# A change to a kernel

A Trainium2 kernel in raw Bass. Each change is traced through the code before it is run; then its result is given, and at the end why.

## The inputs

From the reference program:

~~~python
D_MODEL = 1024
BATCH = 1
SEQ = 512
DEPTH = 2
DEC_BATCH = 8
DEC_SEQ = 1
PAST_LEN = 4096
PAGE_SIZE = 128
N_EVEN = (DEPTH + 1) // 2
N_ODD = DEPTH // 2
POOL_WINDOWS = (2, 4, 8, 16)
POOL_GROUPS = len(POOL_WINDOWS)
POOL_WIDTH = D_MODEL // 2
POOL_GW = POOL_WIDTH // POOL_GROUPS
POOL_BUF = max(POOL_WINDOWS) - 1
MLSTM_HEADS = 4
MLSTM_WIDTH = D_MODEL // 2
MLSTM_HEAD_DIM = MLSTM_WIDTH // MLSTM_HEADS
MLSTM_CHUNK = 128
MIX_WIDTH = POOL_WIDTH + MLSTM_WIDTH
IN_AB = POOL_WIDTH + 4 * MLSTM_WIDTH + 2 * MLSTM_HEADS
S5_GROUP_WIDTH = 16
S5_GROUPS = D_MODEL // S5_GROUP_WIDTH
S5_STATE = 64
S5_CHUNK = 128
S5_DT_MIN = 1e-3
S5_DT_MAX = 1e-1
MOE_GROUPS = 4
MOE_EXPERTS_PER_GROUP = 8
MOE_EXPERTS = MOE_GROUPS * MOE_EXPERTS_PER_GROUP
MOE_TOP_K = 2
MOE_HIDDEN = 256
RMS_EPS = 1e-6
kernel_name = 'hybrid_pool_mlstm_s5_hmoe_step'
~~~

The reference program's inputs, by name, type and shape:

~~~text
x_prompt: float32 [1, 512, 1024]
x_sample: float32 [8, 1, 1024]
state_pool: float32 [1, 8, 15, 512]
state_mlstm_c: float32 [1, 8, 4, 128, 128]
state_mlstm_n: float32 [1, 8, 4, 128]
state_mlstm_m: float32 [1, 8, 4]
state_s5_re: float32 [1, 8, 64, 64]
state_s5_im: float32 [1, 8, 64, 64]
norm_mix: float32 [2, 1024]
norm_ffn: float32 [2, 1024]
norm_final: float32 [1024]
w_in_ab: float32 [1, 1024, 2568]
b_gates: float32 [1, 8]
pool_w: float32 [1, 4, 128, 128]
pool_scale: float32 [1, 512]
w_out_ab: float32 [1, 1024, 1024]
s5_lam_re: float32 [1, 64, 64]
s5_lam_im: float32 [1, 64, 64]
s5_log_step: float32 [1, 64]
s5_b_re: float32 [1, 64, 64, 16]
s5_b_im: float32 [1, 64, 64, 16]
s5_c_re: float32 [1, 64, 16, 64]
s5_c_im: float32 [1, 64, 16, 64]
s5_d: float32 [1, 1024]
w_glu: float32 [1, 1024, 2048]
moe_w_group: float32 [2, 1024, 4]
moe_b_group: float32 [2, 4]
moe_w_expert: float32 [2, 1024, 32]
moe_b_expert: float32 [2, 32]
moe_w_gate: float32 [2, 32, 1024, 256]
moe_w_up: float32 [2, 32, 1024, 256]
moe_w_down: float32 [2, 32, 256, 1024]
~~~

## The kernel

This version passes the check below. Parts that the changes do not touch are left out, as marked.

~~~python
from contextlib import ExitStack
from math import pi
import numpy as np
import concourse.bass as bass
from concourse import mybir
F32 = mybir.dt.float32
I32 = mybir.dt.int32
ALU = mybir.AluOpType
ACT = mybir.ActivationFunctionType
AX = mybir.AxisListType.X
P = 128
D = 1024
# ... lines 13 to 22 left out
PAIRS = GU // 2
CW = 16
L = P // CW
NCH = SEQ // L
# ... lines 27 to 29 left out
E = 32
CAP = 64
ROUNDS = -(-NT // CAP)
EP = E // 2
# ... lines 34 to 37 left out
KQ = 4 * CW
KZERO = (L - 1) * KQ
KROW = 2 * (KZERO + L * KQ)
CONST = {}
_at = 0
for _name, _n in [("ident", P), ("before", P), ("ones", P), ("causal", P), ("window", 4 * NS),
                  ("iota", P), ("reve", E), ("revg", 4), ("tokid", 10),
                  ("row", 10), ("ramp", 4 * CW), ("head", 4 * P), ("last", P), ("diag", CW)]:
# ... lines 46 to 48 left out
def constants():
# ... lines 50 to 69 left out
    t = np.arange(CW)
# ... lines 71 to 77 left out
    put("diag", (p[:, None] % CW == t[None, :]).astype(np.float32))
# ... lines 79 to 142 left out
def bass_hybrid_step(nc, T):
    ctx = ExitStack()
    with ctx:
        sems = {}
        def sem(name):
            if name not in sems:
                sems[name] = ctx.enter_context(nc.semaphore(name))
            return sems[name]
        arena = ctx.enter_context(nc.sbuf_tensor("arena", [P, ARENA], F32))
        idx_list = ctx.enter_context(nc.sbuf_tensor("idx_list", [P, EP], I32))
        idx_dest = ctx.enter_context(nc.sbuf_tensor("idx_dest", [P, EP], I32))
# ... lines 154 to 157 left out
        def place(at, *shape, parts=P, base=0):
            n = int(np.prod(shape))
            assert at + n <= ARENA
            a = arena[base:base + parts, at:at + n]
            if len(shape) == 2:
                a = a.rearrange("p (a b) -> p a b", a=shape[0])
            if len(shape) == 3:
                a = a.rearrange("p (a b c) -> p a b c", a=shape[0], b=shape[1])
            if len(shape) == 4:
                a = a.rearrange("p (a b c d) -> p a b c d", a=shape[0], b=shape[1], c=shape[2])
            return a
# ... lines 169 to 171 left out
        def spread(a, n):
            a = a.unsqueeze(len(a.shape))
            return a.broadcast_to(tuple(a.shape[:-1]) + (n,))
        def spread_mid(a, n):
            a = a.unsqueeze(1)
            return a.broadcast_to((a.shape[0], n) + tuple(a.shape[2:]))
        ident, before, ones, causal = const("ident"), const("before"), const("ones"), const("causal")
# ... lines 179 to 213 left out
        WL = small(EP)
        empty = small(EP)
        A = STAGE_AT
# ... lines 217 to 247 left out
        TU = [place(A + 34128 + 528 * b, 528) for b in range(2)]
# ... lines 249 to 255 left out
        qs = place(A + 1536, H, P, parts=NS)
        DB = place(A + 41524, NS * H)
        WGU = [[[place(A + 4096 * b, KC, 512) for b in range(2)]],
               [[place(A + at + 4096 * b, KC, 512) for b in range(2)] for at in (8192, 24736, 32928)]]
        WGU[1][0][1], WGU[1][1][0] = (place(A + at, KC, 512) for at in (24736, 12288))
        WD = [[[place(A + 8192 + 2048 * b, 4, 512) for b in range(2)]],
              [[place(A + at + 2048 * b, 4, 512) for b in range(2)] for at in (0, 20480, 16384)]]
        XG = [[place(A + at + D * b, D) for b in range(2)] for at in (12288, 4096)]
        XT = [place(A + at, KC, P) for at in (14336, 6144)]
        SIL = [[place(A + 15360 + P * b, P) for b in range(2)], [place(A + at, P) for at in (42400, 41120)]]
        ACTB = [[place(A + at + P * b, P) for b in range(2)] for at in (15616, 41248)]
        AT = [[place(A + at + P * b, P) for b in range(2)] for at in (15872, 41504)]
        OHR = [[place(A + 17536 + P * q, P) for q in range(10)],
               [place(A + 41120 + P * q, P) for q in range(10)]]
        OHR_AGAIN = [[place(A + 16128 + P * q, P) for q in range(10)],
                     [place(A + 7168 + P * q, P) for q in range(8)] + ACTB[1]]
        PICK = [place(A + at, 5, P) for at in (16768, 41760)]
        HELD = [place(A + at, 5, P) for at in (16128, 7168)]
        HELD_TMP = [place(A + at, P) for at in (16768, 7808)]
        HELD_BY = [place(A + at, 2, 2) for at in (16896, 7936)]
        YE = [[place(A + 17408 + D * b, D) for b in range(2)], [GB, place(A + 7168, D)]]
        YL = [place(A + at, 2, 512) for at in (18432, 7168)]
        YG = [[[place(A + at, D) for at in (D * t, late)] for t, late in enumerate((5120, 6144, 7168, 17408, 14336))],
              [[place(A + at + D * j, D) for j in range(2)] for at in (12288, 14336, 28832, 30880)]]
        YG[1].append([place(A + at, D) for at in (20480, 22528)])
        HB = [[place(A + at, D) for at in (27904, 28928, 31040)], [place(A + 22592, D), place(A + 23616, D), GB]]
        HTB = [[place(at + 1024 * b, KC, P) for b in range(2)] for at in (A + 25824, A + 16384)]
        CIN = [place(A + 20224 + 512 * n, PAIRS, CW) for n in range(2)]
        VR = [place(at, 2, L, CW) for at in (A + 21248, A + 19456)]
        VI = [place(at, 2, L, CW) for at in (A + 21504, A + 19712)]
        TURNED = [place(A + 21696 + 2048 * half, 2, PAIRS // 2, NCH) for half in range(2)]
        TMP = place(A + 25824, PAIRS // 2, NCH)
        turn_ = [place(A + 26848 + 32 * n, PAIRS) for n in range(27)]
        PARAMS = place(A + 26848 + 32 * 27, 5 * PAIRS)
        param_ = [PARAMS[:, PAIRS * n:PAIRS * n + PAIRS] for n in range(5)]
        UNIT = [(turn_[12 + 2 * k], turn_[13 + 2 * k]) for k in range(6)]
        S5_AT = A + 21760
        BBR, BBI = place(S5_AT, PAIRS, CW), place(S5_AT + 512, PAIRS, CW)
# ... lines 294 to 299 stand in the diff
        BTMP = [place(A + 30016 + 512 * n, PAIRS, CW) for n in range(2)]
        M = place(A + 24736, PAIRS, 2, P)
        GR, GI = place(A + 32928, PAIRS, L + 1, CW), place(A + 37536, PAIRS, L + 1, CW)
        HC = place(A + 32928, 5, D)
        HX = place(A, GU, TILES, CW)
        HS = place(A + 4096, D)
        JUNK = [place(A + 5120, D), place(A + 38048, D)]
        PAD = place(A + 12288, GU, 2 * CW, parts=XSROWS)
        U = place(A + 5120, GU, UC)
        HR, HI = place(A, PAIRS, SC), place(A + 2304, PAIRS, SC)
        HALF_AT = [A + 10240, A + 24736]
        TS, TC = ([place(at + n, PAIRS // 2, NCH) for at in HALF_AT] for n in (0, 1024))
        RRI = [place(at + 2048, 2, PAIRS // 2, NCH) for at in HALF_AT]
        YK = [place(at, L, 512) for at in HALF_AT]
        TURNS = [place(at, 2 * PAIRS // 2 * NCH) for at in HALF_AT]
        TMQ = [place(at, 2, 4, NCH) for at in (A + 4608, A + 18432)]
        SZ = place(scratch_at + 256, 2, PAIRS, NS)
        BD = [place(A + 19456 + 1024 * n, PAIRS, 2 * CW) for n in range(2)]
        R8 = [place(A + 19456 + 1024 * half, PAIRS // 2, NCH) for half in range(2)]
        KS = place(S5_AT, 2, L, KQ)
        H0R, H0I = place(S5_AT + 1664, PAIRS * NS), place(S5_AT + 1920, PAIRS * NS)
        SHR, SHI = (place(S5_AT + 2176 + 256 * n, PAIRS, NS) for n in range(2))
        SHT = place(scratch_at, PAIRS, NS)
        SKIP = place(A + 21504, KC, CW)
        HEND = place(A + 23296, 2, PAIRS)
        TT = [place(at, 2 * 4, L * KQ) for at in (A + 14336, A + 28832)]
        YT = place(A + 18432, KC, NT)
        WGL_HALVES = [place(at, KC // 2, D) for at in (A + 14336, A + 28832)]
        WGL = place(A + 32928, KC, D)
        SIG = [place(A + 5120 + 512 * b, 512) for b in range(2)]
        GT = [place(A + 6144 + 512 * b, 512) for b in range(2)]
        SUM = place(A + 7168, 2, 512, parts=NS)
        def y_views(q, b):
            out = YK[q // 4][0:SC, :, (q % 4) * P:(q % 4 + 1) * P]
            return (out.rearrange("p l (j b c) -> p b j l c", b=2, c=CW)[:, b],
                    slot("y", q)[0:SC, b, :].rearrange("p (j l c) -> p j l c", j=4, l=L))
        hd, yd, kp = T["hd"], (T["yd0"], T["yd1"]), T["kp"]
        sdk, sdq, sdd = T["sdk"], T["sdq"], T["sdd"]
# ... lines 338 to 340 left out
        def taps(eng, s, half):
            rows = kp.rearrange("(j c) (n w) -> c n j w", c=CW, n=2)
            at = KZERO - KQ * s
            eng.dma_start(TT[half][CW * s:CW * s + CW], rows[:, half, :, at:at + L * KQ]
                          ).then_inc(sem(f"taps_in_{half}"), 16)
        def taps_of_group(pr, b):
            return TT[pr // 16][:, 2 * (pr % 4) + b].rearrange("p (l q c) -> p q l c", l=L, q=4)[:, pr % 16 // 4]
# ... lines 348 to 351 left out
        def first_slots(step, g, l, k):
# ... lines 353 to 355 left out
            scale = rstd[0:n, t:t + 1].unsqueeze(1).broadcast_to((n, 2, 2))
            step(g.tensor_tensor(by, ohp[0:n, t, :, 0:2], scale, ALU.mult))
            for j in range(2):
                hot = OHR[l][5 * j + t][0:n].rearrange("p (e s) -> p e s", e=2)
                out = (HELD[l][0:n, k], HELD_TMP[l][0:n])[j].rearrange("p (e s) -> p e s", e=2)
                step(g.tensor_tensor(out, hot, spread(by[:, j], CAP), ALU.mult))
            return g.tensor_tensor(HELD[l][0:n, k], HELD[l][0:n, k], HELD_TMP[l][0:n], ALU.add)
        def by_group(a):
            return a.rearrange("p (g c) -> p g c", c=CW)
# ... lines 365 to 397 left out
        def _(sp):
# ... lines 399 to 423 left out
            for n in range(10):
# ... lines 425 to 443 left out
                if n in (5, 7):
                    width = 2 * NT * D // P // 10
                    zeros = KZ.rearrange("p k n -> p (k n)")[:, 0:width].unsqueeze(1).broadcast_to((P, 10, width))
# ... lines 447 to 480 left out
            def load_gate_up(l, e, i, s):
                sp.dma_start(WGU[l][i][s], T["w_gu"][l][bass.ds(e, 1)].rearrange("e p k n -> p (e k) n")
                             ).then_inc(sem(f"wgu_in_{l}_{i}_{s}"), 16)
            def load_down(l, p, i, b):
                sp.dma_start(WD[l][i][b], T["w_down"][l][b][bass.ds(p, 1)].rearrange("j p k n -> p (j k) n")
                             ).then_inc(sem(f"wd_in_{l}_{i if l else b}"), 16)
            def experts(l):
                def turns(r):
# ... lines 489 to 496 left out
                    if not isinstance(r, int):
# ... lines 498 to 501 left out
                    if l == 0 or not isinstance(r, int):
# ... lines 503 to 507 left out
                    if l == 0:
                        with sp.Fori(0, EP - 1) as p:
                            pair(p, 0)
                    else:
                        with sp.Fori(0, 4) as k:
                            for i in range(3):
                                pair(3 * k + i, i)
                        pair(12, 0)
                turns(0)
                if l == 0:
                    sp.wait_ge(sem(f"gu_done_{l}"), E)
                    sp.wait_ge(sem(f"xt_done_{l}"), E + 4)
                sp.wait_ge(sem(f"y_out_{l}_1"), 112)
                sp.wait_ge(sem(f"y_out_{l}_0"), 128)
                for k, t in enumerate(combined_order(l)):
                    for j in range(2):
                        at = NT * j + P * t
                        load(YG[l][t][j][0:ROWS[t]], yd[l][at:at + ROWS[t]], f"tile_in_{t}")
                    if l and k == 0:
                        load(GB, T["norms"][4], "norm_in")
                sp.wait_ge(sem("most_ready"), l + 1)
                n = sp.value_load(most[0:1, l:l + 1], min_val=0, max_val=NT)
                with sp.If(n > CAP):
                    with sp.Fori(1, ROUNDS) as r:
                        with sp.If(n > r * CAP):
                            turns(r)
                    if l:
                        sp.wait_ge(sem(f"rounds_done_{l}"), 1)
                        load(GB, T["norms"][4], "norm_in")
                    sp.wait_ge(sem(f"rounds_done_{l}"), 14)
            sp.wait_ge(sem("x_mixed"), 1)
            for n in range(2):
                load(CIN[n], T["s5_cb"][n], "s5_in")
            experts(0)
            sp.wait_ge(sem("turns_out"), 48)
            sp.wait_ge(sem("down_done_0"), E)
            def load_turns(half):
                load(TURNS[half], T["turns"].rearrange("p (h n) -> h p n", h=2)[half], f"turns_in_{half}")
            load_turns(0)
            sp.wait_ge(sem("kz_out"), 48)
            sp.wait_ge(sem("v_ready"), EP)
            load(H0R, T["s5_h0r"], "s5_in")
            load(H0I, T["s5_h0i"], "s5_in")
            sp.wait_ge(sem("taps_ready"), 1)
            sp.dma_start(kv[:, :, KZERO:KROW // 2], KS.rearrange("p n l w -> p n (l w)")).then_inc(sem("taps_out"), 16)
            sp.wait_ge(sem("taps_out"), 16)
            sp.wait_ge(sem("h_2"), 5)
            for s in range(L // 2):
                taps(sp, s, 0)
            ring.wait_full(sp, "zs", 1)
            load_turns(1)
            for s in range(L // 2, L):
                taps(sp, s, 0)
            ring.wait_full(sp, "zs", 7)
            for s in range(L // 2):
                taps(sp, s, 1)
            sp.wait_ge(sem("ends_ready"), 4)
            sp.dma_start(T["s5_p"], HEND).then_inc(sem("stored"), 16)
            sp.dma_start(T["s5_sr"], SHR).then_inc(sem("stored"), 16)
            sp.dma_start(T["s5_si"], SHI).then_inc(sem("stored"), 16)
            ring.wait_full(sp, "y", 3)
            load(WGL_HALVES[0], T["w_glu"][0][:, 0:4], "w_in_0")
            ring.wait_full(sp, "y", 7)
            load(WGL_HALVES[1], T["w_glu"][0][:, 4:8], "w_in_1")
            load(WGL, T["w_glu"][1], "w_out_in")
            ring.wait_full(sp, "yT", KC - 1)
            for s in range(2):
                load_gate_up(1, s, 0, s)
            for b in range(2):
                load_down(1, 0, 0, b)
            ring.wait_full(sp, "gl", 0, TILES)
            for s in range(2):
                load_gate_up(1, 2 + s, 1, s)
            sp.wait_ge(sem("routed"), routed(1, "main", 4))
            for s in range(2):
                load_gate_up(1, 4 + s, 2, s)
            sp.wait_ge(sem("routed"), routed(1, "lg", 4))
            for b in range(2):
                load_down(1, 2, 2, b)
            sp.wait_ge(sem("h_out"), 160)
            for b in range(2):
                load_down(1, 1, 1, b)
# ... lines 590 to 598 left out
        def _(pe):
# ... lines 600 to 607 left out
            pe.sem_inc(sem("m_turned"), 2)
# ... lines 609 to 742 left out
            def router(l, x, tokens_of, w, w_ready):
                emitted = [0]
                def done(mm, *job):
# ... lines 746 to 750 left out
                def main(k, *between):
# ... lines 752 to 757 left out
                    if i == TILES:
                        if l == 0:
                            pe.wait_ge(sem("mlstm_parts"), 4)
                        done(sample_product(o, x, lambda kc: w[:, kc]), "main", k)
# ... lines 762 to 772 left out
                    done(mm, "main", k)
                def transpose(k):
# ... lines 775 to 785 left out
                    done(mm, "tr", k)
                def logits(k):
# ... lines 788 to 797 left out
                    done(mm, "lg", k)
                def position(k):
# ... lines 800 to 808 left out
                    if k != 1:
                        done(mm, "pos", k)
# ... lines 811 to 852 left out
                done(pe.matmul(total_slot(l), ones, both, start=True, stop=True), "total", 0)
# ... lines 854 to 865 left out
            def experts(l):
                def turns(r):
                    if not isinstance(r, int):
# ... lines 869 to 874 left out
                    if isinstance(r, int):
# ... lines 876 to 878 left out
                    pe.sem_inc(sem("marks"), 1)
# ... lines 880 to 885 left out
                    def loads(i):
                        return -(-(EP - i) // SLOTS[l])
# ... lines 888 to 900 left out
                    def pair(p, half, i, lap, follows=True):
# ... lines 902 to 911 left out
                        if isinstance(r, int) and not follows:
# ... lines 913 to 921 left out
                        if l == 0 and isinstance(r, int):
                            pe.wait_ge(sem("v_ready"), p + 1)
                            pe.wait_ge(sem("m_copied"), p + 1)
                            for j in range(2):
                                for ri in range(2):
                                    mm = pe.transpose(ps[:, 4 + j, P * (1 + ri):P * (2 + ri)],
                                                      (VR, VI)[ri][half][:, j].rearrange("p l c -> p (l c)"),
                                                      ident)
                            mm.then_inc(sem("m_turned"), 1)
                    if not isinstance(r, int):
                        for s in range(2):
                            tokens(0, 0, s)
                    if l == 0:
                        with pe.Fori(0, EP // 2 - 1) as k:
                            for half in range(2):
                                pair(2 * k + half, half, 0, 2 * k + half)
                        if isinstance(r, int):
                            pe.wait_ge(sem("most_ready"), l + 1)
                            most_rows = pe.value_load(most[0:1, l:l + 1], min_val=0, max_val=NT)
                        pair(EP - 2, 0, 0, EP - 2)
                        pair(EP - 1, 1, 0, EP - 1, follows=False)
                    else:
# ... lines 944 to 946 left out
                        if isinstance(r, int):
                            pe.wait_ge(sem("most_ready"), l + 1)
                            most_rows = pe.value_load(most[0:1, l:l + 1], min_val=0, max_val=NT)
                        for p in range(12, EP):
                            pair(p, p % 2, p % 3, p // 3, follows=p < EP - 1)
                    if isinstance(r, int):
# ... lines 953 to 1005 left out
            def tap_products(n):
                ring.wait_free(pe, "k", n)
                o = slot("k", n)[:, 0, :]
                for pb in range(4):
                    for pq in range(4):
                        pr = 16 * n + 4 * pb + pq
                        out = o[32 * pq:32 * pq + 32, pb * P:(pb + 1) * P]
                        pe.matmul(out, BD[0][:, pr], GR[:, pr, 0:L], start=True, stop=False)
                        mm = pe.matmul(out, BD[1][:, pr], GI[:, pr, 0:L], start=False, stop=True)
# ... lines 1015 to 1052 left out
            def from_states(pr):
                for h_, g_ in ((HR, GR), (HI, GI)):
                    for b, out in enumerate(outs_of(pr)):
                        half = slice(64 * b, 64 * b + 64)
                        mm = pe.matmul(out, h_[half, pr], g_[half, pr, 1:L + 1], start=False, stop=h_ is HI,
# ... lines 1058 to 1064 left out
            def turned(kc):
# ... lines 1066 to 1068 left out
                transposes(("yT", kc), [(o[:, l // 4, (l % 4) * SC:(l % 4 + 1) * SC],
                                         YK[kc // 4][0:SC, l, at:at + P]) for l in range(L)])
# ... lines 1071 to 1081 left out
            pe.wait_ge(sem("taps_in_0"), 16 * L)
# ... lines 1083 to 1094 left out
            pe.wait_ge(sem("taps_in_1"), 16 * L)
# ... lines 1096 to 1154 left out
        def cmul(tt, outr, outi, ar_, ai_, br_, bi_, x1, x2, sign=1):
            tt(x1, ai_, bi_, ALU.mult)
            tt(outr, ar_, br_, ALU.mult)
            tt(outr, outr, x1, ALU.subtract if sign > 0 else ALU.add)
            tt(x2, ar_, bi_, ALU.mult)
            tt(outi, ai_, br_, ALU.mult)
            tt(outi, outi, x2, ALU.add if sign > 0 else ALU.subtract)
        mag8, lbr, lbi, qr_, qi_, t1, t2 = sp_[:7]
        par_mag8, par_lbr, par_lbi, par_qr, par_qi = param_
        def phases(tt, half, m):
            def unit(a):
                return spread(a[:, PAIRS // 2 * half:PAIRS // 2 * (half + 1)], m)
# ... lines 1167 to 1173 left out
        def _(act):
# ... lines 1175 to 1210 left out
            for n in range(4):
# ... lines 1212 to 1215 left out
                for b in range(2):
                    step(a.copy(in_time(UE[:, n, CW:CW + SEQ], b),
                                src[:, b, 0:2 * P].rearrange("p (i m) -> p i m", i=2)))
                give(act, a.copy(us[:, n], src[:, 1, 2 * P:2 * P + NS]), "z", n)
                if n == 0:
                    act.wait_ge(sem("s5_by_pool"), 1)
                    step(a.activation(par_mag8, turn_a, ACT.Exp, scale=float(L)))
# ... lines 1223 to 1256 left out
            def make_bd(q, step):
                act.wait_ge(sem("s5_by_pool"), 2)
                step(a.copy(BD[q], before[:, 0:1].unsqueeze(1).broadcast_to((P, PAIRS, 2 * CW))))
                for g2 in range(2):
                    ins = a.copy(BD[q][64 * g2:64 * g2 + 64, :, CW * g2:CW * g2 + CW],
                                 (BBR, BBI)[q][64 * g2:64 * g2 + 64])
# ... lines 1263 to 1265 left out
            def clear_pad(step):
                step(a.copy(PAD.rearrange("p g c -> p (g c)"),
                            before[0:XSROWS, 0:1].broadcast_to((XSROWS, 2 * D))))
            def fill_pad(step):
                rows_ = by_group(HS[0:NS])
                step(a.copy(PAD[0:NS, :, CW:2 * CW], rows_))
                a.copy(PAD[XSROWS - NS:XSROWS, :, 0:CW], rows_).then_inc(sem("pad_ready"), 1)
# ... lines 1273 to 1317 left out
                    step(a.activation(warm, ident[:, 0:1], ACT.Sqrt))
                look_at(4)
                tile_root(act, n, ORDER[4], 4)
                normal(4)
                act.wait_ge(sem("softmax_args"), l + 1)
                step(a.activation(gexp, gexp, ACT.Exp))
                a.activation(dexp, dexp, ACT.Exp).then_inc(sem("softmax_exps"), 1)
                for b in range(2):
                    act.wait_ge(sem("first_rows"), 2 * l + b + 1)
                    a.copy(XG[l][0][:, 512 * b:512 * b + 512], main_slot(l, 0)[:, b, :]).then_inc(sem("first_copied"), 1)
            def experts(l):
                def turns(r):
                    if isinstance(r, int):
                        step(a.activation(warm, ident[:, 0:1], ACT.Silu))
                    act.sem_inc(sem("marks"), 1)
                    def pair(p, last=False):
                        n = 2 * p + E * r
                        for s in range(2):
                            act.wait_ge(sem(f"gu_done_{l}"), n + s + 1)
                            act.wait_ge(sem(f"act_ready_{l}"), n + 2)
                            a.activation(SIL[l][s], ps[:, 2 + s, 0:P], ACT.Silu).then_inc(sem(f"silu_{l}"), 1)
                        if last:
                            act.wait_ge(sem("picks_by_pe"), 6 * l + 1)
                            step(a.copy(PICK[l][:, 0:4].rearrange("p t n -> p (t n)"), ps[:, 0, :]))
                            a.copy(PICK[l][:, 4], pick_slot(4)).then_inc(sem("picks_by_act"), 1)
                            act.wait_ge(sem(f"y_out_{l}_1"), 112)
                            act.wait_ge(sem(f"down_done_{l}"), E)
                            a.activation(YL[l][:, 1], ps[:, 7, :], ACT.Copy, scale=WL[:, EP - 1:EP]
                                         ).then_inc(sem("picks_by_act"), 1)
                    with act.Fori(0, EP - 1) as p:
                        pair(p)
                    if isinstance(r, int):
                        act.wait_ge(sem("most_ready"), l + 1)
                        most_rows = act.value_load(most[0:1, l:l + 1], min_val=0, max_val=NT)
                    pair(EP - 1, isinstance(r, int))
                    act.sem_inc(sem("marks"), 1)
                    if isinstance(r, int):
                        return most_rows
# ... lines 1356 to 1361 stand in the diff
                        make_bd(q, step)
                    clear_pad(step)
                for k, t in enumerate(combined_order(l)):
                    act.wait_ge(sem(f"combined_{l}"), k + 1)
                    tile_squares(act, 2 * l + 2, t, JUNK[l], k)
                    tile_root(act, 2 * l + 2, t, k)
                if l == 0:
                    act.wait_ge(sem("h_2"), 4)
                    fill_pad(step)
                with act.If(n > CAP):
                    with act.Fori(1, ROUNDS) as r:
                        with act.If(n > r * CAP):
                            turns(r)
                    act.wait_ge(sem(f"rounds_done_{l}"), 1)
                    for t in range(5):
                        a.activation(JUNK[l], X[:, t, :], ACT.Square, accum_out=ss[:, t:t + 1]
                                     ).then_inc(sem(f"rounds_done_{l}"), 1)
                        act.wait_ge(sem(f"rounds_done_{l}"), t + 2)
                    act.wait_ge(sem(f"rounds_done_{l}"), 7)
                    a.activation(root, var, ACT.Sqrt).then_inc(sem(f"rounds_done_{l}"), 1)
                    act.wait_ge(sem(f"rounds_done_{l}"), 14)
                    if l == 0:
                        done = [14]
                        def again(ins):
                            done[0] += 1
                            ins.then_inc(sem(f"rounds_done_{l}"), 1)
                            act.wait_ge(sem(f"rounds_done_{l}"), done[0])
                        clear_pad(again)
                        fill_pad(again)
            router(0, lambda k: None)
            experts(0)
            def taps_of(n):
                take(act, "k", n)
                give(act, a.copy(KS[:, n].rearrange("p l (q c) -> p q l c", q=4),
                                 slot("k", n)[:, 0, :].rearrange("p (q l c) -> p q l c", q=4, l=L)), "k", n)
            for n in range(2):
                taps_of(n)
            zeros = before[:, 0:1]
            def decays(half):
                step(a.copy(R8[half], spread(mag8[:, PAIRS // 2 * half:PAIRS // 2 * (half + 1)], NCH)))
                a.copy(R8[half][:, :, 0:1], zeros.unsqueeze(1).broadcast_to((P, PAIRS // 2, 1))
# ... lines 1403 to 1422 left out
            for s in range(L // 2, L):
# ... lines 1424 to 1465 left out
        def _(dve):
# ... lines 1467 to 1496 left out
            step(v.memset(UE[:, :, 0:CW], 0.0))
# ... lines 1498 to 1506 left out
            for l in range(2):
                tt(WR[l], WR[l], spread(GK[:, l], 36), ALU.mult)
# ... lines 1509 to 1522 left out
            stt(lf, lf, 0.0, tr_, ALU.min, ALU.subtract)
# ... lines 1524 to 1526 left out
            tt(ar[:, 0:SEQ], li[:, 0:SEQ], bc_[:, 0:SEQ], ALU.subtract)
# ... lines 1528 to 1534 left out
            stt(er[:, 0:SEQ], bc_[:, 0:SEQ], -1.0, mr[:, 0:SEQ], ALU.mult, ALU.subtract)
# ... lines 1536 to 1539 left out
            for g_ in range(4):
                w = 2.0 ** -(g_ + 1)
                tt(sos[:, g_], slot_flat("ws")[:, g_ * NS:(g_ + 1) * NS], us[:, g_], ALU.add)
                ins = v.scalar_tensor_tensor(DT[:, g_, SEQ:NT], sos[:, g_], w, us[:, g_], ALU.mult, ALU.subtract)
# ... lines 1544 to 1555 left out
            tt(SM[:, 4:8], SG[:, 0:4], SG[:, 4:8], ALU.subtract)
            tt(SM[:, 8:12], SM[:, 4:8], m0s, ALU.max)
            tt(SM[:, 0:4], m0s, SM[:, 8:12], ALU.subtract)
            tt(SM[:, 4:8], SM[:, 4:8], SM[:, 8:12], ALU.subtract)
# ... lines 1560 to 1581 left out
            for c in range(TILES):
# ... lines 1583 to 1604 left out
                if c == 0:
                    dve.wait_ge(sem("gate_exps"), 3)
                    tt(ks, ks, spread(SM[:, 4:8], P), ALU.mult)
                    tt(n0s, n0s, spread(SM[:, 0:4], P), ALU.mult)
# ... lines 1609 to 1616 left out
            tt(qs, sq, spread(sden[:, 4:8], P), ALU.mult)
# ... lines 1618 to 1660 left out
            def choose(l, k):
# ... lines 1662 to 1673 left out
                tt(me[0:n].rearrange("p (g k) -> p g k", g=4), el.rearrange("p (g k) -> p g k", g=4),
                   spread(gneg[0:n], 8), ALU.add)
# ... lines 1676 to 1687 left out
                tt(ids[0:n, t], ohp[0:n, t], spread(tokid, E), ALU.mult)
# ... lines 1689 to 1718 left out
            tt(CS, CS, spread(DB, P), ALU.mult)
            kb4 = KB.rearrange("p (n h) k -> p n h k", h=H)
            tt(kb4, kb4, spread(vs.rearrange("p h n -> p n h"), P), ALU.mult)
# ... lines 1722 to 1730 left out
            def router(l, produce):
# ... lines 1732 to 1760 left out
                tt(gexp, LG[:, :, 0:4], spread(gmax, 4), ALU.subtract)
                tt(dexp, m2, m1, ALU.subtract)
# ... lines 1763 to 1773 left out
                for j in range(2):
                    tt(ohw[:, :, j], ohp[:, :, j], spread(pw_[:, j], E), ALU.mult)
# ... lines 1776 to 1790 left out
            def tokens_out(l, n, b):
                dve.wait_ge(sem(f"xt_done_{l}"), n + b + 5)
                v.tensor_tensor(XT[l][:, 4 * b:4 * b + 4], ps[:, b, :].rearrange("p (k t) -> p k t", k=4),
                                spread(GK[:, l, 4 * b:4 * b + 4], P), ALU.mult).then_inc(sem(f"xt_ready_{l}"), 1)
# ... lines 1795 to 1797 left out
            def rows_of_lists(l, src, step):
                held, second = hit[:, 0, 0:EP], hit[:, 1, 0:EP]
                of_pairs(held, src, step)
                step(v.tensor_scalar(empty, held, 0.0, 65536.0, ALU.is_equal, ALU.mult))
                step(v.tensor_scalar(second, held, NT + 0.5, -float(NT), ALU.is_gt, ALU.mult))
                step(v.scalar_tensor_tensor(held, held, -1.0, empty, ALU.add, ALU.add))
                step(v.tensor_tensor(idx_list[:, :], held, second, ALU.add))
                return held, second
            def experts(l):
                def lists_again(r):
                    n = 26
                    def lstep(ins, k):
                        ins.then_inc(sem(f"list_steps_{l}"), 1)
                        dve.wait_ge(sem(f"list_steps_{l}"), n * r + k - n)
                    at = [17]
                    def nstep(ins):
                        at[0] += 1
                        lstep(ins, at[0])
                    for q in range(10):
                        v.tensor_scalar(OHR_AGAIN[l][q], const("iota"), RK.rearrange("p j t -> p (j t)")[:, q:q + 1],
                                        None, ALU.is_equal).then_inc(sem(f"list_steps_{l}"), 1)
                    dve.wait_ge(sem(f"list_steps_{l}"), n * r + 10 - n)
                    dve.sem_inc(sem(f"lists_{l}"), 1)
                    lstep(v.tensor_scalar(QR, RK, 0.0, None, ALU.is_ge), 11)
                    lstep(v.scalar_tensor_tensor(QR, RK, float(CAP), QR, ALU.is_lt, ALU.mult), 12)
                    lstep(v.tensor_scalar(CC, QR, -65536.0, 65536.0, ALU.mult, ALU.add), 13)
                    lstep(v.tensor_tensor(idx_back[:, :], const("row"), CC.rearrange("p j t -> p (j t)"), ALU.add), 14)
                    lstep(v.tensor_tensor(CC, CC, EID, ALU.add), 15)
                    lstep(v.tensor_tensor(CC, CC, RK, ALU.add), 16)
                    lstep(v.tensor_scalar(RK, RK, -float(CAP), None, ALU.add), 17)
                    dve.wait_ge(sem(f"list_done_{l}"), 2 * r + 1)
                    held, _ = rows_of_lists(l, ps[:, 0, 0:E], nstep)
                    dve.sem_inc(sem(f"lists_{l}"), 1)
                    nstep(v.tensor_copy(idx_dest[:, :], held))
                    dve.wait_ge(sem(f"list_done_{l}"), 2 * r + 2)
                    nstep(v.tensor_copy(WL[0:CAP], ps[0:CAP, 1, 0:E:2]))
                    nstep(v.tensor_copy(WL[CAP:P], ps[CAP:P, 1, 1:E:2]))
                    assert at[0] == n
                    dve.sem_inc(sem(f"lists_{l}"), 1)
# ... lines 1837 to 1844 stand in the diff
                                            ).then_inc(sem(f"act_ready_{l}"), 1)
                        for s in range(2):
                            dve.wait_ge(sem(f"at_done_{l}"), n + s + 1)
                            v.tensor_copy(AT[l][s], ps[:, 4 + s, 0:P]).then_inc(sem(f"at_ready_{l}"), 1)
                        if follows:
                            for b in range(2):
                                tokens_out(l, n + 2, b)
                        if last:
                            dve.wait_ge(sem(f"y_out_{l}_1"), 112)
                            dve.wait_ge(sem(f"down_done_{l}"), E - 1)
                            v.tensor_scalar(YL[l][:, 0], ps[:, 6, :], WL[:, EP - 1:EP], None, ALU.mult
                                            ).then_inc(sem(f"y_ready_{l}"), 2)
                        else:
                            if not (isinstance(k, int) and isinstance(r, int) and k + r == 0):
                                gone = 16 * k + 128 * r
                                if half and not isinstance(r, int):
                                    gone = gone - 16
                                dve.wait_ge(sem(f"y_out_{l}_{half}"), gone)
                            w = WL[:, bass.ds(p, 1)].broadcast_to((P, 512))
                            for b in range(2):
                                dve.wait_ge(sem(f"down_done_{l}"), n + b + 1)
                                v.tensor_tensor(YE[l][half][:, 512 * b:512 * b + 512], ps[:, 6 + b, :], w, ALU.mult
                                                ).then_inc(sem(f"y_ready_{l}"), 1)
                        if l == 0 and isinstance(r, int):
                            dve.wait_ge(sem("m_turned"), p + 3)
                            v.tensor_copy(M[:, bass.ds(2 * p, 2)].rearrange("p j r n -> p j (r n)"),
                                          ps[:, 4:6, P:3 * P]).then_inc(sem("m_copied"), 1)
                    if not isinstance(r, int):
                        for s in range(2):
                            tokens_out(l, E * r, s)
                    if isinstance(r, int):
                        ts(QR, RK, float(CAP), None, ALU.is_lt)
                        ts(CC, QR, -65536.0, 65536.0, ALU.mult, ALU.add)
                        tt(CC, CC, EID, ALU.add)
                        tt(CC, CC, RK, ALU.add)
                        for t in range(5):
                            ts(PICK[l][:, t], const("last"), CC[:, 0, t:t + 1], None, ALU.is_equal)
                            stt(PICK[l][:, t], const("last"), CC[:, 1, t:t + 1], PICK[l][:, t], ALU.is_equal, ALU.add)
# ... lines 1883 to 1889 left out
                    if isinstance(r, int):
# ... lines 1891 to 1893 left out
                    pair(E // 2 - 1, E // 4 - 1, 1, False, isinstance(r, int))
                    if isinstance(r, int):
# ... lines 1896 to 1934 left out
                    else:
                        dve.wait_ge(sem(f"more_in_{l}"), 160 * r)
                        dve.sem_inc(sem("marks"), 1)
# ... lines 1938 to 1992 left out
            def states(half, first, count):
                prs = slice(PAIRS // 2 * half + first, PAIRS // 2 * half + first + count)
                x, y, tc, ts_ = (a_[:, first:first + count] for a_ in (RRI[half][:, 0], RRI[half][:, 1],
# ... lines 1996 to 2001 left out
                tt(hr[:, :, 1:NCH], hr[:, :, 1:NCH], y[:, :, 0:n], ALU.subtract)
# ... lines 2003 to 2061 left out
        def _(pool):
# ... lines 2063 to 2090 left out
            pool.sem_inc(sem("s5_by_pool"), 1)
# ... lines 2092 to 2121 left out
            ring.wait_full(pool, "ws")
            for g in range(4):
                src = UE[:, g]
                for q in range(g + 1):
                    d = 2 ** q
                    dst = TU[q % 2]
                    step(g_.tensor_tensor(dst[:, 2 * d - 1:528], src[:, 2 * d - 1:528], src[:, d - 1:528 - d], ALU.add))
                    src = dst
                other = TU[(g + 1) % 2]
                step(g_.tensor_scalar(other[:, CW:528], src[:, CW:528], 2.0 ** -(g + 1), None, ALU.mult))
                ramp = const("ramp")[:, CW * g:CW * g + CW]
                step(g_.tensor_tensor(other[:, CW:2 * CW], src[:, CW:2 * CW], ramp, ALU.mult))
                step(g_.tensor_tensor(DT[:, g, 0:SEQ], other[:, CW:528], UE[:, g, CW:528], ALU.subtract))
                if g == 0:
                    pool.wait_ge(sem("early_parts"), 2)
                pool.sem_inc(sem("pool_mixed"), 1)
            pool.wait_ge(sem("s5_in"), 64)
            cmul(tt, BBR, BBI, spread(qr_, CW), spread(qi_, CW), BIN[0], BIN[1], BTMP[0], BTMP[1])
            step(g_.memset(PWR[:, :, 0], 1.0))
            step(g_.memset(PWI[:, :, 0], 0.0))
            for j in range(1, L + 1):
                cmul(tt, PWR[:, :, j], PWI[:, :, j], PWR[:, :, j - 1], PWI[:, :, j - 1], lbr, lbi, t1, t2)
            for j in range(L):
                step(g_.tensor_copy(BACKR[:, :, j], PWR[:, :, L - 1 - j]))
                step(g_.tensor_copy(BACKI[:, :, j], PWI[:, :, L - 1 - j]))
            pool.sem_inc(sem("s5_by_pool"), 1)
            def experts(l):
                pool.wait_ge(sem("x_tile"), 10 * l + 5)
                for k in range(4):
                    pool.wait_ge(sem("ranked"), 5 * l + k + 1)
                    first_slots(step, g_, l, k).then_inc(sem("first_held"), 1)
                    pool.wait_ge(sem("first_held"), 5 * l + k + 1)
                pool.wait_ge(sem("kz_out"), 48)
                pool.wait_ge(sem("h_out"), 80 * l + 80)
                def matrices(p, half, t):
                    done = [0]
                    def mul_add(out, a, b, c, d, op, tmp):
# ... lines 2159 to 2165 stand in the diff
                        return a[:, two].unsqueeze(2).broadcast_to((P, 2, n, CW))
                    pr_, pi_ = spread(PWR[:, two], CW), spread(PWI[:, two], CW)
# ... lines 2168 to 2180 stand in the diff
                    def gather(p, half):
                        t = p + 16 * r
                        now = idx_now[:, half:half + 1]
                        pool.wait_ge(sem(f"xt_done_{l}"), 2 * t + 2)
                        pool.sem_inc(sem("marks"), 1)
                        g_.tensor_copy(now, idx_list[:, bass.ds(p, 1)]).then_inc(sem(f"idx_{l}"), 1)
                        pool.wait_ge(sem(f"idx_{l}"), t)
                        pool.sem_inc(sem("marks"), 1)
                        g_.indirect_dma_start(out=XG[l][half], out_offset=None, in_=hd,
                                              in_offset=bass.IndirectOffsetOnAxis(ap=now, axis=0),
                                              bounds_check=NT - 1, oob_is_err=False
                                              ).then_inc(sem(f"xg_in_{l}_{half}"), 16)
                    def scatter(p, half):
                        now = idx_now[:, 2 + half:3 + half]
                        pool.wait_ge(sem(f"y_ready_{l}"), 2 * p + E * r + 4)
                        pool.sem_inc(sem("marks"), 1)
                        g_.tensor_copy(now, idx_dest[:, bass.ds(p, 1)]).then_inc(sem(f"idx_dest_{l}"), 1)
                        pool.wait_ge(sem(f"idx_dest_{l}"), p + EP * r + (1 if isinstance(r, int) else 0))
                        pool.sem_inc(sem("marks"), 1)
                        g_.indirect_dma_start(out=yd[l], out_offset=bass.IndirectOffsetOnAxis(ap=now, axis=0),
                                              in_=YE[l][half], in_offset=None,
                                              bounds_check=2 * NT - 1, oob_is_err=False
                                              ).then_inc(sem(f"y_out_{l}_{half}"), 16)
                    def build(p, half):
                        if l == 0 and isinstance(r, int):
                            matrices(p, half, p)
                    if not isinstance(r, int):
                        gather(0, 0)
                    gather(1, 1)
                    gather(2, 0)
                    pool.wait_ge(sem(f"lists_{l}"), 3 * r + 3)
                    pool.sem_inc(sem("marks"), 1)
                    if l == 0 and isinstance(r, int):
                        pool.wait_ge(sem("stored"), 16 * 7)
                        pool.wait_ge(sem("s5_in"), 96)
                        step(g_.tensor_scalar(CIN[1], CIN[1], -1.0, None, ALU.mult))
                    build(0, 0)
                    if isinstance(r, int):
                        pool.wait_ge(sem("most_ready"), l + 1)
                        most_rows = pool.value_load(most[0:1, l:l + 1], min_val=0, max_val=NT)
                    with pool.Fori(0, EP // 2 - 2) as k:
# ... lines 2222 to 2225 left out
                    scatter(EP - 4, 0)
                    gather(EP - 1, 1)
                    build(EP - 3, 1)
                    scatter(EP - 3, 1)
                    build(EP - 2, 0)
                    scatter(EP - 2, 0)
                    build(EP - 1, 1)
                    if not isinstance(r, int):
                        scatter(EP - 1, 1)
                        for s in range(2):
                            pool.wait_ge(sem(f"y_out_{l}_{s}"), 128 * r + 128 - 16 * s)
                        pool.sem_inc(sem("marks"), 1)
                        for j in range(2):
                            if j:
                                pool.wait_ge(sem(f"more_in_{l}"), 160 * r - 80)
                                pool.sem_inc(sem("marks"), 1)
                            for t in range(5):
                                m = ROWS[t]
                                g_.indirect_dma_start(out=X[0:m, t], out_offset=None, in_=yd[l],
                                                      in_offset=bass.IndirectOffsetOnAxis(
# ... lines 2246 to 2248 left out
                    if isinstance(r, int):
# ... lines 2250 to 2261 left out
            tt(SKIP, spread_mid(const("diag"), KC), spread(DSK, CW), ALU.mult)
            def add_turned(q):
# ... lines 2264 to 2266 left out
                tt(out[:, 1], out[:, 1], tmp[:, 0], ALU.subtract)
# ... lines 2268 to 2274 left out
            def last_states(half):
                prs = slice(PAIRS // 2 * half, PAIRS // 2 * (half + 1))
                x, y, tc, ts_ = (a_[:, :, NCH - 1] for a_ in (RRI[half][:, 0], RRI[half][:, 1], TC[half], TS[half]))
                part = SHT[:, 0:PAIRS // 2, 0]
                pool.wait_ge(sem("scanned"), half + 1)
                for end, a_, b_, op in ((HEND[:, 0, prs], x, y, ALU.subtract), (HEND[:, 1, prs], y, x, ALU.add)):
                    tt(end, a_, tc, ALU.mult)
# ... lines 2282 to 2284 left out
            pool.wait_ge(sem("s5_in"), 128)
            for o, x, y, op in ((SHR, H0R, H0I, ALU.subtract), (SHI, H0I, H0R, ALU.add)):
                x, y = (z.rearrange("p (r n) -> p r n", n=NS) for z in (x, y))
                tt(o, x, spread(lbr, NS), ALU.mult)
                tt(SHT, y, spread(lbi, NS), ALU.mult)
# ... lines 2290 to 2314 left out
def kernel(**inputs):
# ... lines 2316 to 2320 left out
    def rep(a):
        return np.broadcast_to(a, (P,) + a.shape)
# ... lines 2323 to 2331 left out
    down = n["moe_w_down"].reshape(2, EP, 4, P, 2, 512).transpose(0, 4, 1, 3, 2, 5)
    glu = n["w_glu"][0]
    arrays = dict(
# ... lines 2335 to 2348 left out
        s5_ls=groups(np.broadcast_to(n["s5_log_step"][0][:, None], (GU, 64))),
# ... lines 2350 to 2378 left out
~~~

## The check

Each version is built for the chip and then run in the instruction-level simulator with its race detector on. The run must end, and the outputs must be finite and agree with the reference within bounds. A version can fail by a data race, a semaphore race, a deadlock, NaN or inf, wrong values, a read of memory that it has not written, or a refusal by the build. The simulator fills memory that was never written with NaN and refuses most reads of bytes that still belong to an earlier tile. The race detector takes semaphore waits and drains, with what follows from them, as order. Queue order serves between TensorE's matmuls and transposes, except in the row-tile case below; on another engine it does not order a compute instruction's write after an earlier compute instruction's read, whatever the distance. It also counts as data races, when nothing orders them, two engines on one PSUM bank and 32-partition quadrant, reads included; two matmuls from different row tiles of one tiling mode into one bank and quadrant; and two Pool instructions in which different Q7 cores both read or both write the same 16 partitions, the cores being counted from each operand's start partition. A wait on an engine's compute instruction covers its earlier compute instructions. Most reads of SBUF or PSUM bytes last written under another tensor's name are refused, padding included.

## Change 1, to the kernel above

~~~diff
--- before.py
+++ after.py
@@ -294,6 +294,7 @@
         sp_ = [place(S5_AT + 1024 + 32 * n, PAIRS) for n in range(20)]
         PWR, PWI = place(S5_AT + 1664, PAIRS, L + 1), place(S5_AT + 1952, PAIRS, L + 1)
         GTMP = place(S5_AT + 2240, 2, L + 1, CW)
+        VTMP = place(A + 42144, 2, L, CW)
         BACKR, BACKI = place(S5_AT + 1024 + 320, PAIRS, L), place(S5_AT + 2528, PAIRS, L)
         DSK = place(S5_AT + 2952, KC)
         BIN = [place(A + 24736 + 512 * n, PAIRS, CW) for n in range(2)]
@@ -1356,6 +1357,7 @@
                 n = turns(0)
                 step(a.activation(warm, ident[:, 0:1], ACT.Sqrt))
                 if l == 0:
+                    act.wait_ge(sem("g_ready"), EP)
                     act.wait_ge(sem("v_ready"), EP)
                     act.wait_ge(sem("m_turned"), EP + 2)
                     for q in range(2):
@@ -1837,8 +1839,24 @@
                 def turns(r):
                     if not isinstance(r, int):
                         lists_again(r)
+                    def inputs_of(p, half):
+                        two = bass.ds(2 * p, 2)
+                        br_, bi_ = (a_[:, two].unsqueeze(2).broadcast_to((P, 2, L, CW)) for a_ in (BBR, BBI))
+                        pr_, pi_ = spread(BACKR[:, two], CW), spread(BACKI[:, two], CW)
+                        dve.wait_ge(sem("s5_by_pool"), 2)
+                        dve.wait_ge(sem("m_turned"), p + 1)
+                        done = 0
+                        for out, other, op in ((VR[half], (br_, bi_), ALU.subtract), (VI[half], (bi_, br_), ALU.add)):
+                            for o, x, y, f in ((out, pr_, other[0], ALU.mult), (VTMP, pi_, other[1], ALU.mult),
+                                               (out, out, VTMP, op)):
+                                done += 1
+                                v.tensor_tensor(o, x, y, f).then_inc(sem("v_steps"), 1)
+                                dve.wait_ge(sem("v_steps"), 6 * p + done)
+                        dve.sem_inc(sem("v_ready"), 1)
                     def pair(p, k, half, follows, last=False):
                         n = 2 * p + E * r
+                        if l == 0 and isinstance(r, int):
+                            inputs_of(p, half)
                         for s in range(2):
                             dve.wait_ge(sem(f"silu_{l}"), n + s + 1)
                             v.tensor_tensor(ACTB[l][s], SIL[l][s], ps[:, 2 + s, P:2 * P], ALU.mult
@@ -2159,7 +2177,7 @@
                         for o, x, y, f in ((out, a, b, ALU.mult), (tmp, c, d, ALU.mult), (out, out, tmp, op)):
                             done[0] += 1
                             g_.tensor_tensor(o, x, y, f).then_inc(sem("matrix_steps"), 1)
-                            pool.wait_ge(sem("matrix_steps"), 12 * t + done[0])
+                            pool.wait_ge(sem("matrix_steps"), 6 * t + done[0])
                             pool.sem_inc(sem("marks"), 1)
                     two = bass.ds(2 * p, 2)
                     def by_step(a, n):
@@ -2168,13 +2186,7 @@
                     cr_, nci = by_step(CIN[0], L + 1), by_step(CIN[1], L + 1)
                     mul_add(GR[:, two], pr_, cr_, pi_, nci, ALU.add, GTMP)
                     mul_add(GI[:, two], pr_, nci, pi_, cr_, ALU.subtract, GTMP)
-                    pr_, pi_ = spread(BACKR[:, two], CW), spread(BACKI[:, two], CW)
-                    br_, bi_ = by_step(BBR, L), by_step(BBI, L)
-                    pool.wait_ge(sem("m_turned"), t + 1)
-                    pool.sem_inc(sem("marks"), 1)
-                    mul_add(VR[half], pr_, br_, pi_, bi_, ALU.subtract, GTMP[:, :, 0:L])
-                    mul_add(VI[half], pr_, bi_, pi_, br_, ALU.add, GTMP[:, :, 0:L])
-                    pool.sem_inc(sem("v_ready"), 1)
+                    pool.sem_inc(sem("g_ready"), 1)
                 def turns(r):
                     pool.wait_ge(sem(f"lists_{l}"), 3 * r + 2)
                     pool.sem_inc(sem("marks"), 1)
~~~

### Trace

1. Hunks in order.
 - Layout: adds `VTMP = place(A + 42144, 2, L, CW)`, 256 words, ending at A+42400.
 - ACT, `l == 0`: adds `act.wait_ge(sem("g_ready"), EP)` before the `v_ready` and `m_turned` waits.
 - DVE: adds `inputs_of(p, half)`, six `tensor_tensor` ops on VR, VI and VTMP. It waits on `s5_by_pool`, `m_turned` and `v_steps`, and increments `v_ready`. It is called at the head of `pair`.
 - Pool: the `matrix_steps` stride goes from 12 to 6.
 - Pool: `matrices` loses the VR/VI build, its `m_turned` wait and its `v_ready` increment, and gains `g_ready`.

2. Sizes. L = 128/16 = 8, PAIRS = 32, CW = 16. GI starts at A+37536 and holds 32·9·16 = 4608 words, so it ends at A+42144. VTMP begins exactly there. `OHR[1]` (A+41120 to A+42400) and `PICK[1]` (A+41760 to A+42400) cover it, but both belong to l = 1, and DVE itself finishes experts(0) before that. `SIL[1][0]` begins at A+42400. Any earlier stage buffers in that range stand in omitted lines, so nothing is concluded about them.

3. Operand rules of the new ops. All operands are fp32 in SBUF, on all 128 partitions from partition 0. Both inputs start in the same quadrant. VTMP is written by op 2 and read by op 3, and the wait `v_steps >= 6p + done` separates them: for p = 0 it reaches 1 to 6, for p = 7 it reaches 43 to 48, for p = 15 it reaches 91 to 96. The Trainium skill's Vector page says that DRAIN does not make a same-engine read-after-write safe; these waits supply the order.

4. Could DVE read BBR, BBI, BACKR or BACKI before they are written? Pool increments `s5_by_pool` a second time only after the BACKR/BACKI copies, each wrapped in `step`. DVE waits for 2.

5. Slot reuse of VR[half]. PE starts `m_turned` at 2 and adds 1 per pair. At p = 0 and 1 the waits 1 and 2 pass at once. At p = 8 the wait is 9 = 2 + 7, meaning pairs 0 to 6 are transposed, and pair 6 was the last user of half 0. At p = 15 it is 16, covering pair 13 on half 1. DVE already waited for `p + 3` at the end of earlier pairs, so this wait cannot block it.

6. Deadlock? PE wants `v_ready >= p + 1` before its transposes. DVE supplies it at the head of pair p, before it waits on SiLU or on PE results of pair p. Pool needs neither for its G build. There is no cycle in the printed lines.

7. Pool's count. Two `mul_add` calls give 6 steps per pair, with t = p. The waits run 1 to 6 for p = 0 and 91 to 96 for p = 15, matching the new stride. GTMP is now used only by Pool.

8. VR and VI overlay. VR[1] starts at A+19456 and VR[0] at A+21248. BD covers A+19456 to A+21504, and CIN covers A+20224 to A+21248. ACT overwrites this area in `make_bd`. Its `m_turned >= 18` covers PE's reads of VR/VI, and the new `g_ready >= 16` covers Pool's reads of CIN. ACT's side is complete. Pool formerly ran `kz_out`, `h_out` and `stored` waits ahead of writing VR; DVE's first VR write now lacks the `h_out` and `stored` waits. Which earlier buffers lay there is not printed, so this place stays undecided.

9. Who else relied on `v_ready`? SP does, after experts(0):
 `sp.wait_ge(sem("v_ready"), EP)` then `load(H0R, T["s5_h0r"], "s5_in")` and `load(H0I, ...)`.
 H0R is S5_AT+1664 to S5_AT+1920 and H0I is S5_AT+1920 to S5_AT+2176. PWR is S5_AT+1664 to S5_AT+1952 and PWI is S5_AT+1952 to S5_AT+2240. The loads therefore overwrite PWR and PWI.

10. Who reads PWR/PWI last? Pool, in `matrices(15)`: `pr_, pi_ = spread(PWR[:, two], CW), ...` feeding GR and GI. For PWR, pair rows 30 and 31 sit at S5_AT+1664+270 to +288, that is S5_AT+1934 to S5_AT+1952, inside H0I. PWI rows 30 and 31 sit at S5_AT+2222 to S5_AT+2240, past H0I's end at 2176. So for p = 15 the PWR reads do collide with the H0I load. This assumes the layout `PAIRS, L + 1` with pair outermost, as `place` gives it.

11. Is that pair ordered before the load by something else? Formerly `v_ready` reached 16 only after Pool's G and V work for p = 15. Now DVE raises it to 16 at the head of its own pair 15, which has no wait on Pool's G work. SP's other waits include these.
 - `y_out_0_0 >= 128` covers eight scatters, the last being `scatter(EP - 2, 0)`. Pool issues that scatter before `build(EP - 1, 1)`, so the build is not covered.
 - `y_out_0_1 >= 112` covers seven scatters, the last being pair 13.
 - `down_done_0 >= 32` comes from PE's down products, which use expert data. PE's transposes need `v_ready` and `m_copied`, both now DVE's.
 - `kz_out` and `turns_out` count DMA stores. `kz_out >= 48` was already met by Pool before its first gather, so it cannot follow build 15.
 - `most_ready` is awaited by Pool before its Fori, hence before build 15.
 - `taps_ready` is awaited only after the two H0 loads.
 SP waits nowhere on `g_ready` in the printed code, and the diff adds that wait only to ACT.

12. Could DVE still be held behind Pool's build 15 through `m_copied` or `m_turned`? These link PE and DVE, and Pool has no part in them. DVE's last pair waits `y_out_0_1 >= 112` and `down_done >= 31`, neither of which follows build 15. DVE's later work comes after `v_ready` is already 16. The order is missing on every schedule, whichever side is faster.

13. PE's reads of GR/GI in `tap_products` also read BD, which ACT writes after `g_ready`. PE's wait on ACT's BD work stands in omitted lines. The overwrite of BBR/BBI by KS is on ACT, after both waits, so it is ordered.

14. Weighing. The certain fault is SP's DMA into H0I (overlaying PWR from S5_AT+1920) against Pool's reads of PWR for pair 15, left unordered because `v_ready` now speaks for DVE alone. Two lesser unknowns, old contents under VTMP and under VR[0], would also appear as data races. The forecast is that the race detector reports a data race; wrong GR or GI values would be only a consequence.

Verdict before the run: it fails with a data race (chance of passing: 5 in 100).

### Result

The version failed with a data race.

~~~text
RaceCondition: Single-core race (core 0)
WRITE(arena) without proper synchronization with prior op READ(arena) which is Pool instruction #433, but this WRITE is only synchronized with Pool instructions through #428. The current op is SDMA packets on HWDGE queue of SP (qSPDynamicHW) engines 0,1,2,3,4,5,6,7,8,9,10,11,12,13,14,15 (#141 on engine 0).
Prior Instruction I-9391 :  PL TensorTensor out=[dt.float32@arena_set+52312:[[52992, 128], [1, 288]]] in=[dt.float32@arena_set+34150:[[52992, 128], [1, 18], [0, 16]], dt.float32@arena_set+31672:[[52992, 128], [16, 2], [0, 9], [1, 16]]] op=AluOpType.mult  update:S[matrix_steps]++1
Current Instruction I-296 :  SP DMACopy out=[dt.float32@arena_set+34136:[[52992, 128], [1, 256]]] in=[dt.float32@in_s5_h0i_set:[[256, 128], [1, 256]]] queue=qSPDynamicHW mode=Copy oob_is_err=True cce_op=AluOpType.bypass single_packet=False ant_dge_precooked=True  update:S[s5_in]+=16
~~~

## Trying a fix

Steps 9 to 11 found this fault. I-9391, Pool #433, reads PWR at word 34150 for pair 15; I-296 loads H0I over words 34136 to 34391. SP's wait on v_ready now follows DVE only, so SP must also wait for g_ready to reach EP.

~~~diff
--- before.py
+++ after.py
@@ -548,4 +548,5 @@
             sp.wait_ge(sem("kz_out"), 48)
             sp.wait_ge(sem("v_ready"), EP)
+            sp.wait_ge(sem("g_ready"), EP)
             load(H0R, T["s5_h0r"], "s5_in")
             load(H0I, T["s5_h0i"], "s5_in")
~~~

Pool raises g_ready to 16 after its wait on the last matrix step, so every PWR and PWI read precedes both loads. The kept v_ready wait covers DVE's BACKI reads before Pool, held by s5_in, writes SHI over them. Build 15 needs nothing that SP issues later, so no deadlock is seen. The risk is a hidden race in later reuse, such as SKIP over VI[0], whose ordering rests on left-out lines; it is likely sound. Chance of passing: 86 in 100.

The patched version passed the check.

The run confirms that the race on PWR is gone and that no second fault shows under this check; the patched version was not run on a chip. The patch cures the fault and keeps both the move to DVE and `VTMP`. It gives up only the overlap of SP's H0 loads with Pool's G build for pair 15. The forecast's view of SKIP over VI[0] rested partly on left-out lines.

## Why change 1 failed

The deciding rule is the message's: a write needs an order after another engine's earlier read of the same words. The overview page of the Trainium skill agrees that unsynchronised access to one memory is a real hazard. Before the change, Pool raised `v_ready` after both its G and V products, so SP's one wait protected these reads. On a chip the load could replace PWR before Pool reads it and spoil GR or GI; whether timing would hit is not run.

The trace in hindsight. The forecast before the first run was right. Steps 9 to 11 decided it, and they hold: they found SP's dependence on `v_ready`, the overlap of PWR rows 30 and 31 with H0I, and the lack of another order.

Steps 2 and 8 left open the earlier contents under VTMP and VR[0], and step 13 left open PE's wait for BD, all on omitted lines. The patched version keeps VTMP and DVE's writes of VR and adds only SP's wait, and the check finds no race in any of the three. They are not faults of the patched version under this check.

To carry over. When part of a block moves to another engine together with its semaphore, list every waiter on that semaphore, DMA queues included, and check whether each also relied on the work that stayed behind. Here the overlay of H0I on PWR needed the new `g_ready` as well.
